# A change to a kernel

A Trainium2 kernel in raw Bass. Each change is traced through the code before it is run; then its result is given, and at the end why.

## The inputs

From the reference program:

~~~python
D_MODEL = 1024
BATCH = 1
SEQ = 256
DEPTH = 2
HEAD_DIM = 64
N_HEADS = D_MODEL // HEAD_DIM
N_HEADS_MOBA = N_HEADS // 2
N_HEADS_DIL = N_HEADS - N_HEADS_MOBA
D_MOBA = N_HEADS_MOBA * HEAD_DIM
D_DIL = N_HEADS_DIL * HEAD_DIM
D_FF = 4 * D_MODEL
MOBA_BLOCK = 256
MOBA_TOPK = 3
MOBA_Q_BLOCK = 32
DILATED_CONFIGS = ((128, 1), (512, 4), (2048, 16))
DIL_Q_BLOCK = 64
ROPE_THETA = 10000.0
NORM_EPS = 1e-6
NEG_INF = -1e30
kernel_name = "hymba_moba_dilated_hybrid"
_drawn_inputs = setup_inputs
def setup_inputs(seed: int = 0) -> dict:
    key = jax.random.key(seed)
    ks = jax.random.split(key, 10)
    f32 = jnp.float32
    return {
        "x": jax.random.normal(ks[0], (BATCH, SEQ, D_MODEL), f32),
        "attn_norm": 1.0 + 0.02 * jax.random.normal(ks[1], (DEPTH, D_MODEL), f32),
        "w_in": jax.random.normal(ks[2], (DEPTH, D_MODEL, 3 * D_MODEL), f32) * D_MODEL ** -0.5,
        "moba_out_norm": 1.0 + 0.02 * jax.random.normal(ks[3], (DEPTH, D_MOBA), f32),
        "dil_out_norm": 1.0 + 0.02 * jax.random.normal(ks[4], (DEPTH, D_DIL), f32),
        "w_out": jax.random.normal(ks[5], (DEPTH, D_MODEL, D_MODEL), f32) * (2 * D_MODEL) ** -0.5,
        "mlp_norm": 1.0 + 0.02 * jax.random.normal(ks[6], (DEPTH, D_MODEL), f32),
        "w_up": jax.random.normal(ks[7], (DEPTH, D_MODEL, D_FF), f32) * D_MODEL ** -0.5,
        "w_down": jax.random.normal(ks[8], (DEPTH, D_FF, D_MODEL), f32) * D_FF ** -0.5,
        "final_norm": 1.0 + 0.02 * jax.random.normal(ks[9], (D_MODEL,), f32),
    }
def setup_inputs(seed=0):
    import zlib
    import numpy as np
    out = dict(_drawn_inputs(seed))
    spreads = {}
    factors = {}
    for name, (base, spread) in spreads.items():
        noise = np.random.default_rng([zlib.crc32(name.encode()), seed]).standard_normal(out[name].shape)
        drawn = base * np.exp(spread * noise) if base else spread * noise
        out[name] = __import__('jax').numpy.asarray(drawn.astype(out[name].dtype))
    for name, factor in factors.items():
        out[name] = (out[name] * factor).astype(out[name].dtype)
    return out
~~~

## The kernel

This version passes the check below. Parts that the changes do not touch are left out, as marked.

~~~python
import math
import numpy as np
import concourse.bass as bass
from concourse import mybir
from contextlib import ExitStack
F32 = mybir.dt.float32
F32R = mybir.dt.float32r
BF16 = mybir.dt.bfloat16
ALU = mybir.AluOpType
ACT = mybir.ActivationFunctionType
P = 128
D_MODEL = 1024
SEQ = 256
DEPTH = 2
HEAD_DIM = 64
HALF = HEAD_DIM // 2
N_HEADS = D_MODEL // HEAD_DIM
SET_HEADS = N_HEADS // 2
D_SET = SET_HEADS * HEAD_DIM
D_FF = 4 * D_MODEL
SCALE = HEAD_DIM ** -0.5
DILATED_CONFIGS = ((128, 1), (512, 4), (2048, 16))
ROPE_THETA = 10000.0
NORM_EPS = 1e-6
NEG_INF = -1e30
TOK = SEQ // P
KT = D_MODEL // P
BANK = 512
CHUNK = 2048
UNIT = CHUNK // 2
RING = 4
UNITS_HELD = 2 * RING
GROUPS = 3 * D_MODEL // BANK
IN_CHUNKS = 2 * GROUPS
OUT_CHUNKS = D_MODEL * D_MODEL // (P * CHUNK)
ATT_UNITS = 2 * (IN_CHUNKS + OUT_CHUNKS)
UPS = D_FF // BANK * 2
CHUNKS = IN_CHUNKS + OUT_CHUNKS + 2 * UPS
UNITS = 2 * CHUNKS
FIRST_UP = IN_CHUNKS + OUT_CHUNKS
WARM_UP = 8
HI_AHEAD = 6
LO_AHEAD = 4
VISITS = CHUNKS // RING
MLP_TURNS = (UPS - 2) // 2
SPLIT_TURNS = MLP_TURNS - 1
GROUP_COLUMNS = [3, 4, 5, 0, 1, 2]
ROPE_GROUPS = {0: 0, 1: 1, 3: 2, 4: 3}
V_GROUPS = {2: 0, 5: 1}
QK_STEPS = [19, 21, 23, 25, 29, 31, 33, 35, 43, 44, 45, 46, 48, 49, 50, 51]
QK_AT = {s: h for h, s in enumerate(QK_STEPS)}
NORM_AT = {s + 1: h for s, h in QK_AT.items()}
TURN_GROUP = 4
TURN_GROUPS = 3 * N_HEADS // TURN_GROUP
TURN_RING = 3 * 4 // TURN_GROUP
PT_AT = {s + 3 + h // 12: h - h // 4 - 1 for s, h in QK_AT.items() if h % 4}
PV_AT = {29: (0, 1), 42: (2, 3), 50: (4, 5), 56: (6, 7)}
QUADS_AT = {19: 0, 29: 4, 42: 8, 48: 12}
SQUARES_LATE = {30: (0, 1), 43: (2, 3), 51: (4, 5), 57: (6, 7)}
LAST_PAIR = {p: pairs[-1] for pairs in PV_AT.values() for p in pairs}
CROSS_AT = [{36: ((4, 0),), 40: ((4, 1),)},
            {8: ((0, 0), (0, 1)), 13: ((1, 0),), 16: ((1, 1),), 36: ((4, 0),), 40: ((4, 1),)}]
SUM_AT = [{36: (4, 0), 40: (4, 1)},
          {8: (0, 0), 9: (0, 1), 14: (1, 0), 16: (1, 1), 36: (4, 0), 40: (4, 1)}]
APART = {(l, *half): n for n, (l, half) in enumerate((l, half) for l in range(DEPTH) for half in SUM_AT[l].values())}
ROPE_ROW = 9
ROPE_AT = {10: (0, 0), 14: (1, 0), 15: (0, 1), 18: (1, 1), 28: (3, 0), 32: (3, 1), 37: (4, 0), 41: (4, 1)}
ROPE_ORDER = {half: n for n, half in enumerate(ROPE_AT.values())}
V_AT = {8 * g + 4 * t + 4: (g, t) for g in V_GROUPS for t in range(TOK)}
TAIL = 56
STAT_D = 47
X_AT = {TAIL + n: n for n in range(2 * TOK)}
PAIRS = N_HEADS // 2
SET_PAIRS = PAIRS // 2
SET_ADDS = SET_PAIRS - 1
HI_LATE = {28: 3, 30: 2}
HI_AT = {s + HI_LATE.get(s, int(s % 8 in (0, 4))): s // 2 + HI_AHEAD for s in range(0, 2 * ATT_UNITS, 2)}
TR_X, TR_M, TRS = 0, KT, 2 * KT
ST_X, ST_D, ST_A, ST_M, STATS = 0, 1, 2, 3, 4
def hybrid_kernel(nc, x_d, w_in, w_out, w_up, w_down, final_g, gain_rows_d, ident_d, masks_d, rope_d,
                  out_d):
    ctx = ExitStack()
    with ctx:
        def sb(name, shape, dt=F32):
            return ctx.enter_context(nc.sbuf_tensor(name, [P, *shape], dt))
        def sem(name):
            return ctx.enter_context(nc.semaphore(name))
        raw = sb("raw", [RING, CHUNK])
        w_hi = sb("w_hi", [RING, CHUNK], F32R)
# ... lines 90 to 119 left out
        gain_rows = ctx.enter_context(nc.sbuf_tensor("gain_rows", [n_gains, P], F32))
# ... lines 121 to 130 left out
        psum = ctx.enter_context(nc.psum_tensor("psum", [P, 8, BANK], F32))
# ... lines 132 to 135 left out
        stat = o_bank[:, 0:TOK]
        x_banks, m_banks = banks[4:8], banks[0:4]
        up_banks = [psum[:, 4:6, :], psum[:, 6:8, :]]
        x_loaded = [sem(f"x_loaded{n}") for n in range(3)]
        masks_loaded = sem("masks_loaded")
        gains_loaded = sem("gains_loaded")
        rope_loaded = sem("rope_loaded")
        final_gain_loaded = sem("final_gain_loaded")
        powers_set = sem("powers_set")
        ones_set = sem("ones_set")
        gains_turned = sem("gains_turned")
        gains_kept = sem("gains_kept")
        raw_ready = [sem(f"raw_ready{n}") for n in range(RING)]
        tile_loaded = [sem(f"tile_loaded{n}") for n in range(3)]
        tiles_loaded = sem("tiles_loaded")
        tile_hi = sem("tile_hi")
        tile_split = sem("tile_split")
        ident_made = sem("ident_made")
        first_lo_half = sem("first_lo_half")
        first_ready = [sem(f"first_ready{n}") for n in range(2)]
        first_hi = sem("first_hi")
        hi_done = sem("hi_done")
        split_done = sem("split_done")
        weights_used = sem("weights_used")
        half_done = sem("half_done")
        x_updated = sem("x_updated")
# ... lines 162 to 203 left out
        in_v = w_in.rearrange("l (k p) n -> l p k n", p=P)
# ... lines 205 to 207 left out
        def used(l, u):
            return l * UNITS + u + (1 + UNITS_HELD)
        def group_bank(g, t):
            return banks[3 * t]
        def qk_banks(g, hg):
            first = 2 * hg + 4 * int(g == 1)
            return psum[:, first:first + 2, :]
        def qk_half(l, g, hg):
            return l * 8 + ROPE_ORDER[g, hg]
        def as_loaded(part):
            return part.rearrange("p (n i c) -> p n i c", i=2, c=HALF)
        def halves_apart(unit):
            return unit.rearrange("p (i n c) -> p n i c", i=2, c=HALF)
        def tile_apart(w, k):
            part = slice(k // 2 % 2 * UNIT, (k // 2 % 2 + 1) * UNIT)
            return halves_apart(w[:, k // 4, part])[:, k % 2 * SET_HEADS:(k % 2 + 1) * SET_HEADS, :, :]
        def turns_heads(c):
            return isinstance(c, int) and c < IN_CHUNKS and c // 2 in ROPE_GROUPS
        def turn_blocks(j):
            first = j % TURN_RING * TURN_GROUP
            return range(first, first + TURN_GROUP)
        def last_head(j):
            return (TURN_GROUP * (j + 1) - 1) // 3
        def turned_through(h):
            return (3 * h + 2) // TURN_GROUP + 1
        def buffer_left(l, g, hg):
            return max(qk_half(l_, *half) + 1 for l_ in range(l + 1) for half in ROPE_ORDER
                       if half[1] == hg and qk_half(l_, *half) < qk_half(l, g, hg))
        def score_bank(h):
            return banks[(1, 2, 4, 5)[h % 4]]
        def half_group(l, g):
            return l * (GROUPS - 1) + g
        def turned_tile(x_or_m, k):
            return x_or_m[k % 4][:, k // 4 * SEQ:(k // 4 + 1) * SEQ]
        def o_tile(p):
            return o_bank[:, p % 2 * SEQ:(p % 2 + 1) * SEQ]
        def o_gain(p):
            column = p + (2 * KT + SET_PAIRS if p < SET_PAIRS else 2 * KT - SET_PAIRS)
            return gains[:, column:column + 1]
        def visit(l, c):
            return l * (16 * VISITS) + 16 * (c // RING + 1)
        def wait_all(eng, constant, *others):
            values = [eng.compute_val(value) for _, value in others]
            eng.wait_ge(*constant)
            for (other, _), value in zip(others, values):
                eng.wait_ge(other, value)
        @block.sync
        def _(sp):
            sp.dma_start(x[:, :, 0:SEQ], x_v[:, :, 0:SEQ]).then_inc(x_loaded[0], 16)
            sp.dma_start(x[:, :, SEQ:BANK], x_v[:, :, SEQ:BANK]).then_inc(x_loaded[1], 16)
            def load(l, c, slot, src, k, after_first=False):
                pool_too = [(first_lo_half, l)] if after_first and l > 0 else []
                wait_all(sp, (split_done, UNITS_HELD), (split_done, l * UNITS + c * 2 + 2), *pool_too)
                sp.dma_start(raw[:, slot, :].rearrange("p (k n) -> p k n", k=k), src)\
                    .then_inc(raw_ready[slot], 16)
            def at(view, l):
                return view[bass.ds(l, 1)].rearrange("a p k n -> p (a k) n")
            for l in range(DEPTH):
                cols = slice(GROUP_COLUMNS[0] * BANK, (GROUP_COLUMNS[0] + 1) * BANK)
                if l == 0:
                    for k in range(2, 4):
                        part = slice(k * BANK, (k + 1) * BANK)
                        sp.dma_start(raw[:, 0, part].rearrange("p (k n) -> p k n", k=1),
                                     at(in_v[:, :, k:k + 1, cols], l)).then_inc((tile_loaded[2], raw_ready[0])[k - 2], 16)
                    sp.dma_start(x[:, :, BANK:D_MODEL], x_v[:, :, BANK:D_MODEL]).then_inc(x_loaded[2], 16)
                    for half in range(2):
                        k = 4 + 2 * half
                        sp.dma_start(raw[:, 1, half * UNIT:(half + 1) * UNIT].rearrange("p (k n) -> p k n", k=2),
                                     at(in_v[:, :, k:k + 2, cols], l))\
                            .then_inc((tiles_loaded, raw_ready[1])[half], 16)
                else:
                    wait_all(sp, (split_done, UNITS_HELD), (split_done, l * UNITS + 2))
                    sp.dma_start(raw[:, 0, 0:BANK].rearrange("p (k n) -> p k n", k=1),
                                 at(in_v[:, :, 0:1, cols], l)).then_inc(first_ready[0], 16)
                    sp.dma_start(raw[:, 0, BANK:UNIT].rearrange("p (k n) -> p k n", k=1),
                                 at(in_v[:, :, 1:2, cols], l)).then_inc(first_ready[1], 16)
                    sp.dma_start(raw[:, 0, UNIT:CHUNK].rearrange("p (k n) -> p k n", k=2),
                                 at(in_v[:, :, 2:4, cols], l)).then_inc(raw_ready[0], 16)
                for c in range(2 if l == 0 else 1, IN_CHUNKS):
                    cols = GROUP_COLUMNS[c // 2] * BANK
                    load(l, c, c % RING, at(in_v[:, :, 4 * (c % 2):4 * (c % 2) + 4, cols:cols + BANK], l), 4,
                         after_first=c == RING)
                    if l == 0 and c == RING - 1:
                        sp.dma_start(rope_tab[:, :, :], rope_d).then_inc(rope_loaded, 16)
                        sp.dma_start(masks[:, :, :], masks_d).then_inc(masks_loaded, 16)
                for n in range(OUT_CHUNKS):
                    c = IN_CHUNKS + n
                    k = 2 * ((n + 2) % OUT_CHUNKS)
                    load(l, c, c % RING, at(out_v[:, :, k:k + 2, :], l), 2)
                def load_up(l, c, i, slot):
                    src = up_v[bass.ds(l, 1), :, :, bass.ds(i * SEQ, SEQ)]
                    load(l, c, slot, src.rearrange("a p k n -> p (a k) n"), KT)
                def load_down(l, c, i, slot):
                    src = down_v[bass.ds(l, 1), :, bass.ds(i * 2, 2), :]
                    load(l, c, slot, src.rearrange("a p k n -> p (a k) n"), 2)
                load_up(l, FIRST_UP, 0, FIRST_UP % RING)
                with sp.Fori(0, MLP_TURNS) as j:
                    c = j * 4 + (FIRST_UP + 1)
                    load_up(l, c, j * 2 + 1, 1)
# ... lines 307 to 314 left out
            def store(t, n):
                cols = slice(n * BANK, (n + 1) * BANK)
                sp.dma_start(out_d[0][t * P:(t + 1) * P, cols], x[:, t, cols]).then_inc(out_written, 16)
            sp.wait_ge(final_by_act, 1)
            store(0, 1)
            sp.wait_ge(final_by_dve, 1)
            store(0, 0)
            sp.wait_ge(final_by_dve, 2)
            store(1, 0)
            sp.wait_ge(out_written, 16 * 4)
        @block.gpsimd
        def _(pool):
            pool.memset(ones[:, :], 1.0).then_inc(powers_set, 1)
            pool.memset(powers[:, 0, :], -0.5).then_inc(powers_set, 1)
            pool.memset(powers[:, 1, :], -1.0).then_inc(powers_set, 1)
            pool.wait_ge(powers_set, 3)
            pool.affine_select(ident[:, :], ones[:, :].broadcast_to([P, P]), [[-1, P]], ALU.is_equal, 0.0,
                               base=0, channel_multiplier=1).then_inc(ident_made, 1)
            def inverse_rms(l, n, width=D_MODEL):
                if n in (ST_X, ST_M):
                    wait_all(pool, (powers_set, 3), (summed, l * 2 + int(n == ST_M) + 2))
                    pool.tensor_scalar(means[:, n, :], sums[:, n, :], 1.0 / width, NORM_EPS,
                                       ALU.mult, ALU.add).then_inc(mean_done, 1)
                pool.wait_ge(mean_done, l * STATS + n + 1)
                pool.tensor_tensor(rstd[:, n, :], means[:, n, :], powers[:, int(n == ST_M), :],
                                   ALU.pow).then_inc(rstd_done, 1)
            def rope_sum(l, g, hg):
                j, n = ROPE_GROUPS[g], qk_half(l, g, hg)
                pool.wait_ge(rope_terms, n + 1)
                if l > 0 or j > 1:
                    pool.wait_ge(scored, l * N_HEADS + (4 * hg + 4 if j > 1 else 4 * hg + 4 - SET_HEADS))
                dst = (q_t, k_t)[j % 2][:, hg, :, :]
                a, b = (r[:, n % 2, :].rearrange("p (i t) -> p i t", i=2) for r in (rope_a, rope_b))
                pool.tensor_tensor(dst[:, 0, :], a[:, 0, :], b[:, 1, :], ALU.subtract)
                pool.tensor_tensor(dst[:, 1, :], a[:, 1, :], b[:, 0, :], ALU.add).then_inc(rope_done, 1)
            def add_squares(l, p):
                st, n = divmod(p, SET_PAIRS)
                pool.wait_ge(o_squared, l * PAIRS + p + 1)
                before = (l * 2 + st) * SET_ADDS + n - 1
                if before > 0:
                    pool.wait_ge(o_sums_added, before)
                if n == 1 and before > 0:
                    pool.wait_ge(o_summed, l * 2 + st)
                pool.tensor_tensor(o_sum[:, :], o_sq[:, 0, :] if n == 1 else o_sum[:, :], o_sq[:, n % 2, :],
                                   ALU.add).then_inc(o_sums_added, 1)
            for l in range(DEPTH):
                if l > 0:
                    pool.wait_ge(hi_done, l * UNITS + 1)
                    pool.tensor_tensor(tile_apart(w_lo, 1), as_loaded(raw[:, 0, BANK:UNIT]),
                                       tile_apart(w_hi, 1).bitcast(F32), ALU.subtract)\
                        .then_inc(first_lo_half, 1)
                inverse_rms(l, ST_X)
                for g, hg in ROPE_ORDER:
                    rope_sum(l, g, hg)
                    if (g, hg) == (3, 0):
                        add_squares(l, 1)
                add_squares(l, 2)
                add_squares(l, 3)
                inverse_rms(l, ST_D)
                for p in range(SET_PAIRS + 1, PAIRS):
                    add_squares(l, p)
                inverse_rms(l, ST_A)
                inverse_rms(l, ST_M)
            for t in range(TOK):
                pool.wait_ge(mean_done, DEPTH * STATS + t + 1)
                pool.tensor_tensor(rstd[:, ST_X, t:t + 1], means[:, ST_X, t:t + 1], powers[:, 0, t:t + 1],
                                   ALU.pow).then_inc(rstd_done, 1)
        @block.scalar
        def _(act):
            for k in range(2):
                cols = slice(GROUP_COLUMNS[0] * BANK, (GROUP_COLUMNS[0] + 1) * BANK)
                act.dma_start(raw[:, 0, k * BANK:(k + 1) * BANK], w_in[0, k * P:(k + 1) * P, cols])\
                    .then_inc(tile_loaded[k], 16)
                if k == 0:
                    act.dma_start(gain_rows[:, :], gain_rows_d).then_inc(gains_loaded, 16)
            act.wait_ge(powers_set, 3)
            act.activation(squares[:, 0, 0:TOK], powers[:, 0, :], ACT.Copy).then_inc(summed, 1)
            act.sem_inc(p_copied, 1)
            act.sem_inc(exp_done, 2)
            def hi(l, c, slot, half, seen=None):
                if seen is not None:
                    act.wait_ge(raw_ready[slot], seen)
                act.wait_ge(weights_used, l * UNITS + c * 2 + (half + 1))
                part = slice(half * UNIT, (half + 1) * UNIT)
                dst, src = w_hi[:, slot, part], raw[:, slot, part]
                if turns_heads(c):
                    dst, src = halves_apart(dst), as_loaded(src)
                act.copy(dst, src).then_inc(hi_done, 1)
            def turned_to_hi(l, n, tile, dst, gain):
                act.wait_ge(turned, l * TRS + n + 1)
                if n == TR_X:
                    act.wait_ge(gains_done, l + 1)
                act.activation(dst, tile, ACT.Copy, scale=gains[:, gain:gain + 1]).then_inc(turned_hi, 1)
            def o_square(l, p):
                added = (l * 2 + p // SET_PAIRS) * SET_ADDS + (p % SET_PAIRS // 2)
                if added > 0:
                    act.wait_ge(o_sums_added, added)
                act.activation(o_sq[:, p % 2, :], o_tile(p), ACT.Square).then_inc(o_squared, 1)
            def o_to_hi(l, p):
                act.activation(ot_hi[:, p, :], o_tile(p), ACT.Copy, scale=o_gain(p)).then_inc(o_hi_done, 1)
            def square_sums(l, n):
                act.wait_ge(summed, l * 2 + int(n == ST_M) + 1)
                for t in range(TOK):
                    last = act.activation(squares[:, t, :], x[:, t, :], ACT.Square,
                                          accum_out=sums[:, n, t:t + 1])
                last.then_inc(summed, 1)
            for l in range(DEPTH):
                def x_to_hi(l, k):
                    turned_to_hi(l, TR_X + k, turned_tile(x_banks, k), xt[:, k, 0, :], k)
                def tile_to_hi(k, loaded):
                    act.wait_ge(*loaded)
                    part = slice(k % 4 * BANK, (k % 4 + 1) * BANK)
                    act.copy(tile_apart(w_hi, k), as_loaded(raw[:, k // 4, part]))\
                        .then_inc(hi_done if k % 2 else tile_hi, 1)
                if l == 0:
                    act.wait_ge(weights_used, UNITS_HELD)
                    for k in range(4):
                        tile_to_hi(k, (*[(sem_, 16) for sem_ in tile_loaded], (raw_ready[0], 16))[k])
                        x_to_hi(l, k)
                    tile_to_hi(4, (tiles_loaded, 16))
                    x_to_hi(l, 4)
                    x_to_hi(l, 5)
                    tile_to_hi(5, (tiles_loaded, 16))
                    x_to_hi(l, 6)
                    x_to_hi(l, 7)
                else:
                    act.wait_ge(weights_used, l * UNITS + 1)
                    act.wait_ge(first_ready[0], l * 16)
                    act.copy(tile_apart(w_hi, 0), as_loaded(raw[:, 0, 0:BANK])).then_inc(first_hi, 1)
                    act.wait_ge(first_ready[1], l * 16)
                    act.copy(tile_apart(w_hi, 1), as_loaded(raw[:, 0, BANK:UNIT])).then_inc(hi_done, 1)
                    for k in range(4):
                        x_to_hi(l, k)
                for u in range(3 if l == 0 else 1, HI_AHEAD):
                    hi(l, u // 2, u // 2 % RING, u % 2, visit(l, u // 2))
                    if l > 0 and u == 2:
                        for k in range(4, KT):
                            x_to_hi(l, k)
                square_sums(l, ST_X)
                for s in range(2 * ATT_UNITS):
                    if s in V_AT:
                        g, t = V_AT[s]
                        if t == 0:
                            act.wait_ge(half_done, half_group(l, g))
                        else:
                            act.wait_ge(weights_used, used(l, 4 * g + 3))
                        act.wait_ge(rstd_done, l * STATS + ST_X + 1)
                        act.activation(v[:, V_GROUPS[g], t, :], group_bank(g, t)[:, :], ACT.Copy,
                                       scale=rstd[:, ST_X, t:t + 1]).then_inc(v_done, 1)
                    for g, hg in CROSS_AT[l].get(s, ()):
                        if g > 0 and hg == 0:
                            act.wait_ge(half_done, half_group(l, g))
                        else:
                            act.wait_ge(weights_used, used(l, 4 * g + 3))
                        if hg + l > 0 or g > 0:
# ... lines 470 to 504 left out
                def h_to_hi(l, i, b, c_up):
                    act.wait_ge(weights_used, used(l, c_up * 2 + 1))
                    act.copy(up_cross[:, :, :], up_banks[b][:, :, SEQ:2 * SEQ]).then_inc(cross_copied, 1)
                    act.wait_ge(h_done, l * UPS + i + 1)
                    act.wait_ge(weights_used, used(l, i * 4 + (2 * (FIRST_UP - 2) + 1)))
                    act.copy(h_hi[:, b, :, :], up_sq[:, :, :]).then_inc(h_hi_done, 1)
                def hi_chunk(l, c, slot, seen):
                    for half in range(2):
                        hi(l, c, slot, half, seen if half == 0 else None)
# ... lines 514 to 543 left out
        def _(dve):
            dve.sem_inc(split_done, UNITS_HELD)
            dve.sem_inc(x_updated, 2 * TOK)
            def lo(l, c, slot, half):
                dve.wait_ge(hi_done, l * UNITS + c * 2 + (half + 1))
                part = slice(half * UNIT, (half + 1) * UNIT)
                lo_t, src, hi_t = w_lo[:, slot, part], raw[:, slot, part], w_hi[:, slot, part].bitcast(F32)
                if turns_heads(c):
                    lo_t, src, hi_t = halves_apart(lo_t), as_loaded(src), halves_apart(hi_t)
                dve.tensor_tensor(lo_t, src, hi_t, ALU.subtract).then_inc(split_done, 1)
            def turned_to_lo(l, n, tile, hi_t, lo_t, gain, left):
                dve.wait_ge(turned_hi, l * TRS + left + 1)
                dve.scalar_tensor_tensor(out=lo_t, in0=tile, scalar=gains[:, gain:gain + 1],
                                         in1=hi_t.bitcast(F32), op0=ALU.mult, op1=ALU.subtract)\
                    .then_inc(turned_lo, 1)
            def x_to_lo(l, tr, tiles, k, gain0):
                turned_to_lo(l, tr + k, turned_tile(tiles, k), xt[:, k, 0, :], xt[:, k, 1, :], gain0 + k, tr + k)
            def o_to_lo(l, p):
                dve.wait_ge(o_hi_done, l * PAIRS + LAST_PAIR[p] + 1)
                dve.scalar_tensor_tensor(out=ot_lo[:, p, :], in0=o_tile(p), scalar=o_gain(p),
                                         in1=ot_hi[:, p, :].bitcast(F32), op0=ALU.mult, op1=ALU.subtract)\
                    .then_inc(o_split, 1)
            def o_mean(l, n, stat):
                dve.wait_ge(o_summed, l * 2 + int(n == ST_A) + 1)
                dve.tensor_scalar(means[:, n, :], stat, 1.0 / D_SET, NORM_EPS, ALU.mult, ALU.add)\
                    .then_inc(mean_done, 1)
            def norm(l, h):
                dve.wait_ge(exp_done, l * N_HEADS + h + 3)
                dve.reciprocal(row_inv[:, :, h:h + 1], row_sum[:, :, h:h + 1]).then_inc(inv_done, 1)
                dve.wait_ge(inv_done, l * N_HEADS + h + 1)
                for t in range(TOK):
                    part = probs[:, h % 4, 0:P] if t == 0 else probs[:, h % 4, P:3 * P]
                    last = dve.tensor_scalar(part, part, row_inv[:, t, h:h + 1], None, ALU.mult)
                last.then_inc(normed, 1)
            def add_to_x(bank, t, n, stat, done):
                part = x[:, t, n * BANK:(n + 1) * BANK]
                dve.scalar_tensor_tensor(out=part, in0=bank[:, :], scalar=rstd[:, stat, t:t + 1], in1=part,
                                         op0=ALU.mult, op1=ALU.add).then_inc(done, 1)
            def scale_rope(l):
                wait_all(dve, (rope_loaded, 16), (row_turned, l + 1))
                if l > 0:
                    dve.wait_ge(rope_terms, l * 8)
                dve.tensor_tensor(rope_r[:, :, :], rope_tab[:, :, :],
                                  row_bank[:, 0:SEQ].unsqueeze(1).broadcast_to([P, 2, SEQ]), ALU.mult)\
                    .then_inc(rope_scaled, 1)
            def add_cross(l, g, hg):
                dve.wait_ge(cross_kept, APART[l, g, hg] + 1)
                dve.tensor_tensor(qk_raw[:, hg, :, :], qk_banks(g, hg)[:, :, 0:SEQ], qk_raw[:, hg, :, :], ALU.add)\
                    .then_inc(acc_summed, 1)
            def rope_products(l, g, hg):
# ... lines 594 to 597 left out
                if (l, g, hg) in APART:
                    dve.wait_ge(acc_summed, APART[l, g, hg] + 1)
                    raw_qk = qk_raw[:, hg, :, :]
                else:
                    early = hg == 0 and g > 0
                    dve.wait_ge(*((half_done, half_group(l, g)) if early else (weights_used, used(l, 4 * g + 3))))
                    if g == 3:
                        raw_qk = group_bank(g, hg)[:, :].rearrange("p (i t) -> p i t", i=2)
                    else:
                        raw_qk = qk_banks(g, hg)[:, :, 0:SEQ]
                a, b = (r[:, n % 2, :].rearrange("p (i t) -> p i t", i=2) for r in (rope_a, rope_b))
# ... lines 609 to 611 left out
            def first_lo(l):
                dve.wait_ge(first_hi, l)
                dve.tensor_tensor(tile_apart(w_lo, 0), as_loaded(raw[:, 0, 0:BANK]),
                                  tile_apart(w_hi, 0).bitcast(F32), ALU.subtract).then_inc(split_done, 1)
            dve.memset(squares[:, 1, 0:BANK], 1.0).then_inc(ones_set, 1)
            dve.wait_ge(gains_turned, 1)
            dve.tensor_copy(gains[:, :], banks[7][:, 0:layer_gains]).then_inc(gains_done, 1)
            def keep_gains():
                dve.tensor_copy(gains_all[:, 0:n_gains], banks[7][:, 0:n_gains])
                dve.tensor_copy(gains_all[:, n_gains:n_gains + layer_gains], banks[7][:, 0:layer_gains])\
                    .then_inc(gains_kept, 1)
            for l in range(DEPTH):
                def tile_to_lo(k):
                    dve.wait_ge(*((hi_done, k // 2 + 1) if k % 2 else (tile_hi, k // 2 + 1)))
                    part = slice(k % 4 * BANK, (k % 4 + 1) * BANK)
                    dve.tensor_tensor(tile_apart(w_lo, k), as_loaded(raw[:, k // 4, part]),
                                      tile_apart(w_hi, k).bitcast(F32), ALU.subtract)\
                        .then_inc(split_done if k % 2 else tile_split, 1)
                def x_lo(k):
                    x_to_lo(l, TR_X, x_banks, k, 0)
                if l == 0:
                    dve.wait_ge(gains_done, 1)
                    for k in range(4):
                        tile_to_lo(k)
                        x_lo(k)
                        if k == 0:
                            keep_gains()
                    tile_to_lo(4)
                    x_lo(4)
                    x_lo(5)
                    tile_to_lo(5)
                    x_lo(6)
                    x_lo(7)
                else:
                    lo(l, 0, 0, 1)
                    lo(l, 1, 1, 0)
# ... lines 648 to 705 left out
                def square_relu(l, i, b):
                    dve.wait_ge(cross_copied, l * UPS + i + 1)
                    dve.tensor_tensor(up_cross[:, :, :], up_banks[b][:, :, 0:SEQ], up_cross[:, :, :], ALU.add)\
                        .then_inc(up_summed, 1)
                    dve.wait_ge(up_summed, l * UPS + i + 1)
                    dve.scalar_tensor_tensor(out=up_sq[:, :, :], in0=up_cross[:, :, :], scalar=0.0,
                                             in1=up_cross[:, :, :], op0=ALU.max, op1=ALU.mult).then_inc(h_done, 1)
                def h_to_lo(l, i, b):
                    dve.wait_ge(h_hi_done, l * UPS + i + 1)
                    dve.tensor_tensor(h_lo[:, b, :, :], up_sq[:, :, :],
                                      h_hi[:, b, :, :].bitcast(F32), ALU.subtract).then_inc(h_split, 1)
                def lo_chunk(l, c, slot):
                    for half in range(2):
                        lo(l, c, slot, half)
                def slice_and_split(l, i, b, c, slot):
                    square_relu(l, i, b)
                    lo(l, c, slot, 0)
                    h_to_lo(l, i, b)
                    lo(l, c, slot, 1)
# ... lines 725 to 751 left out
            def last_update(t, n):
                l = DEPTH - 1
                if (t, n) == (1, 1):
                    dve.wait_ge(weights_used, used(l, UNITS - 1))
                else:
                    dve.wait_ge(acc_mlp_done, l * 3 + 2 * t + n + 1)
                add_to_x(acc_d[t][n], t, n, ST_M, x_updated)
            def final_mean(t):
                dve.wait_ge(summed, DEPTH * 2 + 2 * t + 3)
                dve.scalar_tensor_tensor(out=means[:, ST_X, t:t + 1], in0=sums[:, 0, t:t + 1], scalar=NORM_EPS,
                                         in1=sums[:, 1, t:t + 1], op0=ALU.add, op1=ALU.add)\
                    .then_inc(mean_done, 1)
            def gain_only(t):
                dve.wait_ge(x_updated, 2 * TOK * DEPTH + 2 * t + 2)
                dve.tensor_tensor(rope_a[:, t, :], x[:, t, BANK:D_MODEL], final_gain[:, BANK:D_MODEL], ALU.mult)\
                    .then_inc(x_gained, 1)
            def gain_and_norm(t):
                dve.wait_ge(rstd_done, DEPTH * STATS + t + 1)
                dve.scalar_tensor_tensor(out=x[:, t, 0:BANK], in0=x[:, t, 0:BANK], scalar=rstd[:, ST_X, t:t + 1],
                                         in1=final_gain[:, 0:BANK], op0=ALU.mult, op1=ALU.mult)\
                    .then_inc(final_by_dve, 1)
# ... lines 773 to 783 left out
        @block.tensor
        def _(pe):
            pe.sem_inc(weights_used, UNITS_HELD)
            pe.sem_inc(p_turned, TURN_RING)
            pe.sem_inc(pv_done, 4)
            pe.wait_ge(ones_set, 1)
            def warm_up(n):
                for _ in range(n):
                    pe.matmul(banks[6][:, :], squares[:, 1, 0:P], squares[:, 1, 0:BANK], start=True, stop=True)
            warm_up(8)
            pe.wait_ge(ident_made, 1)
            def unit_ready(l, c, half):
                pe.wait_ge(split_done, l * UNITS + c * 2 + (half + 1 + UNITS_HELD))
            def three(out, s_hi, s_lo, m_hi, m_lo, first, last):
                pe.matmul(out, s_hi, m_hi, start=first, stop=False)
                pe.matmul(out, s_hi, m_lo, start=False, stop=False)
                return pe.matmul(out, s_lo, m_hi, start=False, stop=last)
            def turn(out, src, k):
                for t in range(TOK):
                    last = pe.transpose(out[:, t * P:(t + 1) * P], src[:, t, k * P:(k + 1) * P], ident[:, :])
                return last
            def turn_x(tiles, ks):
                for k in ks:
                    turn(turned_tile(tiles, k), x, k).then_inc(turned, 1)
            def feature_tile(w, k, slot, hg, i):
                first = k % 4 // 2 * UNIT + i * BANK + (k % 2 * 2 + hg) * P
                return w[:, slot, first:first + P]
            def with_both(g, k, slot, hg, i, first):
                return pe.matmul(qk_banks(g, hg)[:, i, :], feature_tile(w_hi, k, slot, hg, i),
                                 xt[:, k, :, :].rearrange("p a b -> p (a b)"), start=first, stop=False)
            def with_lo(g, k, slot, hg, i):
                return pe.matmul(qk_banks(g, hg)[:, i, SEQ:2 * SEQ], feature_tile(w_lo, k, slot, hg, i), xt[:, k, 0, :],
                                 start=False, stop=k == KT - 1)
            def both_tiles(g, k, slot, hg):
                for i in range(2):
                    with_both(g, k, slot, hg, i, k == 0)
                for i in range(2):
                    last = with_lo(g, k, slot, hg, i)
                return last
            def half_in_one_bank(hg, i, k, slot):
                out = group_bank(3, hg)[:, i * SEQ:(i + 1) * SEQ]
                return three(out, feature_tile(w_hi, k, slot, hg, i), feature_tile(w_lo, k, slot, hg, i),
                             xt[:, k, 0, :], xt[:, k, 1, :], k == 0, k == KT - 1)
            def together(g, k, slot, hg, i):
                return three(qk_banks(g, hg)[:, i, 0:SEQ], feature_tile(w_hi, k, slot, hg, i),
                             feature_tile(w_lo, k, slot, hg, i), xt[:, k, 0, :], xt[:, k, 1, :], k == 0, k == KT - 1)
            def first_project_in(k):
                slot = k // 4
                tiles = [(hg, i) for hg in range(2) for i in range(2)]
                pe.wait_ge((tile_hi, hi_done)[k % 2], k // 2 + 1)
                pe.wait_ge(turned_hi, k + 1)
                for hg, i in tiles:
                    pe.matmul(qk_banks(0, hg)[:, i, 0:SEQ], feature_tile(w_hi, k, slot, hg, i), xt[:, k, 0, :],
                              start=k == 0, stop=False)
                if k % 2 == 0:
                    pe.wait_ge(tile_split, k // 2 + 1)
                else:
                    unit_ready(0, k // 4, k // 2 % 2)
                for hg, i in tiles:
                    pe.matmul(qk_banks(0, hg)[:, i, 0:SEQ], feature_tile(w_lo, k, slot, hg, i), xt[:, k, 0, :],
                              start=False, stop=False)
                pe.wait_ge(turned_lo, k + 1)
                for hg, i in tiles:
                    last = pe.matmul(qk_banks(0, hg)[:, i, 0:SEQ], feature_tile(w_hi, k, slot, hg, i),
                                     xt[:, k, 1, :], start=False, stop=False)
                if k % 2 == 1:
                    last.then_inc(weights_used, 1)
            def project_in(l, s):
# ... lines 852 to 855 left out
                half, j = s % 8 // 4, s % 4
                if half == 0 and g == 3 and j < 2:
                    unit_ready(l, 2 * g + j, 1)
                elif half == 0 and g != 3:
                    unit_ready(l, 2 * g + j // 2, j % 2)
                if j == 0:
                    if g == 1 and half == 1:
                        pe.wait_ge(rope_scaled, l + 1)
                    elif g == 2:
# ... lines 865 to 923 left out
            def project_out(l, acc, k, u, t, n, first, last):
                c = u // 2
                cols = slice((u % 2) * UNIT + n * BANK, (u % 2) * UNIT + (n + 1) * BANK)
                tok = slice(t * P, (t + 1) * P)
                return three(acc[t][n][:, :], ot_hi[:, k, tok], ot_lo[:, k, tok],
                             w_hi[:, c % RING, cols], w_lo[:, c % RING, cols], first, last)
# ... lines 930 to 986 left out
            def sum_squares(l, st, stat):
                pe.wait_ge(powers_set, 3)
                pe.wait_ge(o_sums_added, (l * 2 + st + 1) * SET_ADDS)
                for t in range(TOK):
                    last = pe.matmul(stat[:, t:t + 1], o_sum[:, t * P:(t + 1) * P], ones[:, :],
                                     start=True, stop=True)
                last.then_inc(o_summed, 1)
            def up_row(l, c, slot, b, k):
                if k % 4 == 0:
                    unit_ready(l, c, k // 4)
                cols = [slice(k * SEQ + f * P, k * SEQ + (f + 1) * P) for f in range(2)]
                for f in range(2):
                    pe.matmul(up_banks[b][:, f, :], w_hi[:, slot, cols[f]],
                              xt[:, k, :, :].rearrange("p a b -> p (a b)"), start=k == 0, stop=False)
                for f in range(2):
                    last = pe.matmul(up_banks[b][:, f, SEQ:2 * SEQ], w_lo[:, slot, cols[f]], xt[:, k, 0, :],
                                     start=False, stop=k == KT - 1)
                if k % 4 == 3:
                    last.then_inc(weights_used, 1)
            def up(l, c, slot, b):
                for k in range(KT):
                    up_row(l, c, slot, b, k)
            def down(l, i, c, slot, b, first=False, last=False):
                pe.wait_ge(h_split, l * UPS + i + 1)
                if last:
                    unit_ready(l, c, 1)
                    for step in range(2 * TOK):
                        n, t = divmod(step, TOK) if l + 1 < DEPTH else (step % 2, step // 2)
                        if step == 2 * TOK - 1 and l + 1 < DEPTH:
                            pe.wait_ge(x_updated, l * 4 + 6)
                            turn_x(x_banks, range(4))
                        for j in range(2):
                            cols = slice(j * UNIT + n * BANK, j * UNIT + (n + 1) * BANK)
                            tok = slice(t * P, (t + 1) * P)
                            mm = three(acc_d[t][n][:, :], h_hi[:, b, j, tok], h_lo[:, b, j, tok],
                                       w_hi[:, slot, cols], w_lo[:, slot, cols], False, j == 1)
                        if step < 2 * TOK - 1:
                            mm.then_inc(acc_mlp_done, 1)
                    mm.then_inc(weights_used, 2)
                    return
                for j in range(2):
                    unit_ready(l, c, j)
                    for t in range(TOK):
                        for n in range(2):
                            cols = slice(j * UNIT + n * BANK, j * UNIT + (n + 1) * BANK)
                            tok = slice(t * P, (t + 1) * P)
                            mm = three(acc_d[t][n][:, :], h_hi[:, b, j, tok], h_lo[:, b, j, tok],
                                       w_hi[:, slot, cols], w_lo[:, slot, cols], first and j == 0, False)
                    mm.then_inc(weights_used, 1)
            for l in range(DEPTH):
                for s in range(4 * IN_CHUNKS):
                    if s == 0 and l == 0:
                        pe.wait_ge(x_loaded[0], 16)
                        turn_x(x_banks, range(1))
                        pe.wait_ge(gains_loaded, 16)
                        pe.transpose(banks[7][:, 0:n_gains], gain_rows[:, :], ident[0:n_gains, 0:n_gains])\
                            .then_inc(gains_turned, 1)
                        turn_x(x_banks, range(1, 2))
                        warm_up(1)
                    if s == 1 and l == 0:
                        pe.wait_ge(x_loaded[1], 16)
                        turn_x(x_banks, range(2, 3))
                        pe.wait_ge(gains_kept, 1)
                        turn_x(x_banks, range(3, 4))
                    if s == (3 if l == 0 else 2):
                        pe.wait_ge(x_loaded[2], 16)
                        pe.wait_ge(x_updated, l * 4 + 4)
                        pe.wait_ge(turned_lo, l * TRS + TR_X + 4)
                        turn_x(x_banks, range(4, KT))
                    project_in(l, s)
                    attention(l, s)
                for t in range(TOK):
                    for n in range(2):
                        if t == 0:
                            pe.wait_ge(v_done, l * 4 + 2 + n + 1)
                        else:
                            pe.wait_ge(masked, l * N_HEADS + SET_HEADS + 4 + n + 1)
                        for k in range(4):
# ... lines 1065 to 1075 left out
                def first_tokens(k):
                    unit_ready(l, (u0 + k) // 2, k % 2)
                    pe.wait_ge(o_split, l * PAIRS + SET_PAIRS + k + 1)
                    for n in range(2):
                        project_out(l, acc_a, 4 + k, u0 + k, 0, n, k == 0, False)
# ... lines 1081 to 1116 left out
def shape_constants():
    ident = np.eye(P, dtype=np.float32)
    inv = (1.0 / ROPE_THETA ** (np.arange(0, HEAD_DIM, 2, dtype=np.float64) / HEAD_DIM)).astype(np.float32)
    ang = (np.arange(SEQ, dtype=np.float32)[:, None] * inv[None, :]).astype(np.float64)
    rope = np.stack([np.cos(ang).T, np.sin(ang).T], axis=1).astype(np.float32)
    rope = np.ascontiguousarray(np.tile(rope, (P // HALF, 1, 1)))
    d = np.arange(P)[:, None] - np.arange(2 * P)[None, :] + P
    counts = sum(((d <= w) & (d % r == 0)).astype(np.int64) for w, r in DILATED_CONFIGS)
    dilated = np.where((d >= 0) & (counts > 0), np.log(np.maximum(counts, 1)) / SCALE, NEG_INF)
    causal = np.where(d >= 0, 0.0, NEG_INF)
    masks = np.ascontiguousarray(np.stack([dilated, causal], axis=1).astype(np.float32))
    return ident, masks, rope
_INS = ["x", "w_in", "w_out", "w_up", "w_down", "final_norm"]
def kernel(**inputs):
# ... lines 1131 to 1140 left out
    args = [nc.dram_tensor(n, a.shape, _mybir.dt.from_np(a.dtype), kind="ExternalInput").ap()
            for n, a in arrays.items()]
    args.append(nc.dram_tensor("out", (1, SEQ, D_MODEL), _mybir.dt.float32, kind="ExternalOutput").ap())
# ... lines 1144 to 1147 left out
~~~

## The check

Each version is built for the chip and then run in the instruction-level simulator with its race detector on. The run must end, and the outputs must be finite and agree with the reference within bounds. A version can fail by a data race, a semaphore race, a deadlock, NaN or inf, wrong values, a read of memory that it has not written, or a refusal by the build. The simulator fills memory that was never written with NaN and refuses most reads of bytes that still belong to an earlier tile. The race detector takes semaphore waits and drains, with what follows from them, as order. Queue order serves between TensorE's matmuls and transposes, except in the row-tile case below; on another engine it does not order a compute instruction's write after an earlier compute instruction's read, whatever the distance. It also counts as data races, when nothing orders them, two engines on one PSUM bank and 32-partition quadrant, reads included; two matmuls from different row tiles of one tiling mode into one bank and quadrant; and two Pool instructions in which different Q7 cores both read or both write the same 16 partitions, the cores being counted from each operand's start partition. A wait on an engine's compute instruction covers its earlier compute instructions. Most reads of SBUF or PSUM bytes last written under another tensor's name are refused, padding included.

## Change 1, to the kernel above

~~~diff
--- before.py
+++ after.py
@@ -38,7 +38,6 @@
 CHUNKS = IN_CHUNKS + OUT_CHUNKS + 2 * UPS
 UNITS = 2 * CHUNKS
 FIRST_UP = IN_CHUNKS + OUT_CHUNKS
-WARM_UP = 8
 HI_AHEAD = 6
 LO_AHEAD = 4
 VISITS = CHUNKS // RING
@@ -253,6 +252,7 @@
                 eng.wait_ge(other, value)
         @block.sync
         def _(sp):
+            sp.dma_start(gain_rows[:, :], gain_rows_d).then_inc(gains_loaded, 16)
             sp.dma_start(x[:, :, 0:SEQ], x_v[:, :, 0:SEQ]).then_inc(x_loaded[0], 16)
             sp.dma_start(x[:, :, SEQ:BANK], x_v[:, :, SEQ:BANK]).then_inc(x_loaded[1], 16)
             def load(l, c, slot, src, k, after_first=False):
@@ -265,10 +265,6 @@
             for l in range(DEPTH):
                 cols = slice(GROUP_COLUMNS[0] * BANK, (GROUP_COLUMNS[0] + 1) * BANK)
                 if l == 0:
-                    for k in range(2, 4):
-                        part = slice(k * BANK, (k + 1) * BANK)
-                        sp.dma_start(raw[:, 0, part].rearrange("p (k n) -> p k n", k=1),
-                                     at(in_v[:, :, k:k + 1, cols], l)).then_inc((tile_loaded[2], raw_ready[0])[k - 2], 16)
                     sp.dma_start(x[:, :, BANK:D_MODEL], x_v[:, :, BANK:D_MODEL]).then_inc(x_loaded[2], 16)
                     for half in range(2):
                         k = 4 + 2 * half
@@ -381,12 +377,10 @@
                                    ALU.pow).then_inc(rstd_done, 1)
         @block.scalar
         def _(act):
-            for k in range(2):
+            for k in range(4):
                 cols = slice(GROUP_COLUMNS[0] * BANK, (GROUP_COLUMNS[0] + 1) * BANK)
                 act.dma_start(raw[:, 0, k * BANK:(k + 1) * BANK], w_in[0, k * P:(k + 1) * P, cols])\
-                    .then_inc(tile_loaded[k], 16)
-                if k == 0:
-                    act.dma_start(gain_rows[:, :], gain_rows_d).then_inc(gains_loaded, 16)
+                    .then_inc((*tile_loaded, raw_ready[0])[k], 16)
             act.wait_ge(powers_set, 3)
             act.activation(squares[:, 0, 0:TOK], powers[:, 0, :], ACT.Copy).then_inc(summed, 1)
             act.sem_inc(p_copied, 1)
@@ -428,8 +422,11 @@
                         .then_inc(hi_done if k % 2 else tile_hi, 1)
                 if l == 0:
                     act.wait_ge(weights_used, UNITS_HELD)
-                    for k in range(4):
-                        tile_to_hi(k, (*[(sem_, 16) for sem_ in tile_loaded], (raw_ready[0], 16))[k])
+                    x_to_hi(l, 0)
+                    x_to_hi(l, 1)
+                    tile_to_hi(1, (tile_loaded[1], 16))
+                    for k in (2, 3):
+                        tile_to_hi(k, (tile_loaded[2], 16) if k == 2 else (raw_ready[0], 16))
                         x_to_hi(l, k)
                     tile_to_hi(4, (tiles_loaded, 16))
                     x_to_hi(l, 4)
@@ -631,10 +628,12 @@
                     x_to_lo(l, TR_X, x_banks, k, 0)
                 if l == 0:
                     dve.wait_ge(gains_done, 1)
+                    dve.wait_ge(tile_loaded[0], 16)
+                    dve.tensor_copy(tile_apart(w_hi, 0), as_loaded(raw[:, 0, 0:BANK])).then_inc(tile_hi, 1)
                     for k in range(4):
                         tile_to_lo(k)
                         x_lo(k)
-                        if k == 0:
+                        if k == 1:
                             keep_gains()
                     tile_to_lo(4)
                     x_lo(4)
@@ -790,7 +789,7 @@
             def warm_up(n):
                 for _ in range(n):
                     pe.matmul(banks[6][:, :], squares[:, 1, 0:P], squares[:, 1, 0:BANK], start=True, stop=True)
-            warm_up(8)
+            warm_up(6)
             pe.wait_ge(ident_made, 1)
             def unit_ready(l, c, half):
                 pe.wait_ge(split_done, l * UNITS + c * 2 + (half + 1 + UNITS_HELD))
@@ -1036,16 +1035,17 @@
             for l in range(DEPTH):
                 for s in range(4 * IN_CHUNKS):
                     if s == 0 and l == 0:
-                        pe.wait_ge(x_loaded[0], 16)
-                        turn_x(x_banks, range(1))
                         pe.wait_ge(gains_loaded, 16)
                         pe.transpose(banks[7][:, 0:n_gains], gain_rows[:, :], ident[0:n_gains, 0:n_gains])\
                             .then_inc(gains_turned, 1)
-                        turn_x(x_banks, range(1, 2))
+                        warm_up(1)
+                        pe.wait_ge(x_loaded[0], 16)
+                        turn_x(x_banks, range(2))
                         warm_up(1)
                     if s == 1 and l == 0:
                         pe.wait_ge(x_loaded[1], 16)
                         turn_x(x_banks, range(2, 3))
+                    if s == 2 and l == 0:
                         pe.wait_ge(gains_kept, 1)
                         turn_x(x_banks, range(3, 4))
                     if s == (3 if l == 0 else 2):
~~~

### Trace

1. Hunks in order.
- `WARM_UP` is deleted. The printed PE code uses the literal in `warm_up(8)`.
- SP issues the `gain_rows` load first (`gains_loaded`), and loses the loads of `raw[:, 0]` tiles 2 and 3.
- ACT's queue now loads tiles 0 to 3, with increments on `tile_loaded[0..2]` and `raw_ready[0]`.
- ACT at l = 0: `tile_to_hi(0)` is gone. `x_to_hi(0)` and `x_to_hi(1)` come first, then tile 1, then tiles 2 and 3.
- DVE makes `tile_apart(w_hi, 0)` with `tensor_copy` and increments `tile_hi`. `keep_gains` moves from k = 0 to k = 1.
- PE: `warm_up(6)`; the gains transpose into `banks[7]` precedes the x turns; one more `warm_up(1)`; the wait on `gains_kept` and the turn of tile 3 move from s = 1 to s = 2.

2. `WARM_UP`: no printed line reads the name. This closes as far as the printed lines go.

3. Gain load on SP. There is one increment of 16, one waiter (`pe.wait_ge(gains_loaded, 16)`), and the transpose reads `gain_rows` after it. The buffer and its shape are unchanged. Closed by that wait.

4. Tile loads on ACT. Each `w_in[0, k*P:(k+1)*P, cols]` is [128, 512] and goes to columns k·512 to (k+1)·512 of slot 0. For k = 2 and 3 the DRAM rows match those `in_v[:, :, k:k+1, cols]` gave under "l (k p) n -> l p k n". Is `raw_ready[0]` shared by two loads in flight? The next printed load of slot 0 is c = 4, which waits for split_done ≥ 0 + 8 + 2 = 10. That is the initial 8 plus the increments of tiles 1 and 3, and `tile_to_lo(3)` follows ACT's hi copy of tile 3, itself behind `raw_ready[0]` ≥ 16. The two loads do not overlap. DVE's new read of raw tile 0 is also before `tile_to_lo(3)` on DVE, and a wait on that instruction covers it.

5. Legality of the new copy. `dve.tensor_copy(tile_apart(w_hi, 0), as_loaded(raw[:, 0, 0:BANK]))` goes SBUF to SBUF, in the same views that the ACT copy used, with fp32 input and F32R output. It is a 4-byte write with one tensor input, so no quadrant concern arises. Its data wait is `dve.wait_ge(tile_loaded[0], 16)`. Fine.

6. Who increments `tile_hi` now? Before, ACT gave 1, 2 and 3 for tiles 0, 2 and 4, all from one engine in order. Now the increment for tile 0 comes from DVE, and those for tiles 2 and 4 come from ACT. The waits are `tile_hi, k // 2 + 1`: DVE `tile_to_lo(0)` wants ≥ 1 and PE `first_project_in(0)` wants ≥ 1; tile 2 wants ≥ 2 on both.
Can ACT's tile 2 increment come first and supply the 1? Walk ACT:
- `x_to_hi(0)` waits turned ≥ 1 and gains_done ≥ 1.
- `x_to_hi(1)` waits turned ≥ 2.
- `tile_to_hi(1, (tile_loaded[1], 16))`.
- `tile_to_hi(2)` waits tile_loaded[2] ≥ 16, copies, increments `tile_hi`.

Walk DVE: the `gains_done` increment, its wait, the `tile_loaded[0]` wait, the copy, `tile_hi` increment.
ACT's chain contains `gains_done`, which DVE raises before the new copy, and never anything DVE raises after it.

7. Does PE supply the missing order? turned values 1 and 2 come from `turn_x(x_banks, range(2))` at s = 0, before `project_in(0, 0)`. Turn 3 is issued at s = 1, behind the projection of tile 0, and it gates only `x_to_hi(0, 2)`, which stands after `tile_to_hi(2)` in the loop. So PE does not hold ACT's `tile_hi` increment for tile 2 back.
Do the DMAs give order? `tile_loaded[0]` and `tile_loaded[2]` belong to separate DMAs on ACT's queue. The Trainium skill (DMA: Bandwidth & Descriptors) states that completion is not FIFO per issuing engine. Even with tile 0 loaded, DVE's copy may still be in flight when ACT finishes tile 2.

8. Consequence. The wait `tile_hi` ≥ 1 can be met by DVE's increment or by ACT's. With ACT's, DVE `tile_to_lo(0)` would read `tile_apart(w_hi, 0)` without completion of its own copy, and the skill's VectorE page says the DRAIN does not make a same-engine read after write safe. PE's first matmuls would read the hi tile with nothing behind it as well. On the likely timing ACT has two x copies and tile 1 ahead of tile 2, so DVE probably gets there first and values come out right; the ambiguity stands all the same.

9. Is wait ≥ 2 ambiguous too? The third increment is tile 4 on ACT, after `x_to_hi(3)`, which needs turned ≥ 4, issued by PE at s = 2 behind `project_in` at s = 0 and `gains_kept`. `gains_kept` follows DVE's tile 0 copy on DVE, and tile 2 is earlier on ACT. Values 2 and 3 are therefore settled; only value 1 is in doubt.

10. `hi_done`: tiles 1 and 3 come from ACT, in order, and DVE waits 1 then 2. Unchanged.

11. `keep_gains` at k = 1, looking for a cycle. DVE needs hi_done ≥ 1 and turned_hi ≥ 2, both from ACT with turned ≥ 2 at s = 0. PE at s = 1 turns tile 2 into `banks[6]`, projects tile 1 (turned_lo ≥ 2, given by `x_lo(1)`), and at s = 2 waits `gains_kept` ≥ 1. DVE's k = 2 needs turned_hi ≥ 3, from turn 3 at s = 1. At s = 3, turned_lo ≥ 4 needs turn 4, issued at s = 2. No cycle in the printed lines; `project_in` is partly left out.

12. PSUM. `x_banks` are banks 4 to 7. DVE reads `banks[7]` for the gains while PE writes banks 4, 5 and 6 only: the warm-ups use `banks[6]`, and turns 0, 1, 2 use 4, 5, 6. Turn 3 into `banks[7]` is behind `gains_kept`. The added `warm_up(1)` in `banks[6]` precedes turn 2 on TensorE, whose writes land in issue order. `warm_up` reads `squares[:, 1]` after `ones_set`. No conflict.

13. Weighing. Layout, loads, banks and progress all hold. The one fault is `tile_hi`, raised by two engines whose first increments nothing orders, with two waits for 1 behind them. The clash over who meets the wait depends only on the order relations, so a detector should see it whatever the timing; the data race on `w_hi` is its consequence on a possible schedule. The forecast is a semaphore race.

Verdict before the run: it fails with a semaphore race (chance of passing: 7 in 100).

### Result

The version failed with a semaphore race.

~~~text
SemaphoreRace: Activation (I-493) increments semaphore 119:tile_hi from 1 to 2 and is not ordered after DVE (I-1435)'s wait for it >= 1, which can be met by DVE (I-1433) (incremented it to 1) and also by this update: on hardware the wait may pass after either.
~~~

## Trying a fix

Steps 6 to 8 found this: I-1433 is DVE's tile 0 copy, I-1435 the wait in `tile_to_lo(0)`, I-493 ACT's tile 2 copy. The repair must order ACT's increment after DVE's; one ACT wait serves both readers of value 1.

~~~diff
--- before.py
+++ after.py
@@ -426,4 +426,5 @@
                     x_to_hi(l, 1)
                     tile_to_hi(1, (tile_loaded[1], 16))
+                    act.wait_ge(tile_hi, 1)
                     for k in (2, 3):
                         tile_to_hi(k, (tile_loaded[2], 16) if k == 2 else (raw_ready[0], 16))
~~~

ACT's own increments follow the new wait, so only DVE's copy can meet it, and `tile_hi` passes 1 in one order. Both waits for 1 then have later increments ordered after the one they counted. Counts are unchanged. DVE's copy needs `gains_done` and `tile_loaded[0]`, neither of which depends on later ACT work, so no cycle arises. A fault hidden behind the first remains possible, notably in left-out lines, but the printed ones show none. Chance of passing: 90 in 100.

The patched version passed the check.

The pass confirms that `act.wait_ge(tile_hi, 1)` settles which engine raises `tile_hi` first; no run tested the moved loads or warm-ups alone, and the patched version was not run on a chip. The fault is cured with more order than the data needs. ACT's copy of tile 2 reads nothing of tile 0, yet it now waits for DVE's copy and so for `tile_loaded[0]`, which gives up that overlap. The sentence of the try that the repair "must order ACT's increment after DVE's" holds only while both engines raise `tile_hi`: a semaphore of its own for DVE's copy, with the waits and counts changed to match, would remove the ambiguity without that order.

## Why change 1 failed

The settled rule for a wait for at least a count decides the case: an increment that the wait did not count is safe when it is ordered after the wait or after the increments that it counted. The failing version had neither order. Before the change, ACT raised `tile_hi` for tiles 0, 2 and 4 in its own order.

A chip could be harmed (not run). PE could read an unwritten hi tile, and DVE could read its own copy stale.

The trace in hindsight. The forecast was right, by the right cause. Steps 6 and 7 decided it, and their conclusion holds.

Step 12 is false in "PE writes banks 4, 5 and 6 only". `first_project_in` also writes `qk_banks(0, hg)`, banks 0 to 3, and may overlap `keep_gains`. `banks[7]` is still not among them, so the step's conclusion stands.

Steps 2 and 11 rested partly on left-out lines. The patched version's pass settles for the checker the doubts about the deleted `WARM_UP` and about a cycle through `keep_gains`.

To carry over. When one of several copies that raise a counting semaphore moves to another engine, check for each wait that every increment it does not count, from either engine, is ordered after the wait or after the increments that the wait counted.
